# A change to a kernel

A Trainium2 kernel in Tile. Each change is traced through the code before it is run; then its result is given, and at the end why.

## The inputs

From the reference program:

~~~python
D_MODEL = 1024
BATCH = 1
SEQ = 512
DEPTH = 2
MEM_LEN = 256
GRID_W = 64
CHUNK = 128
Q_BLOCK = 128
EPS = 1e-6
GM_GROUPS = 4
GM_GROUP_DIM = 128
GM_WIDTH = GM_GROUPS * GM_GROUP_DIM
HEAD_DIM = 64
N_Q_HEADS = 8
N_KV_HEADS = 2
Q_PER_KV = N_Q_HEADS // N_KV_HEADS
ATT_WIDTH = N_Q_HEADS * HEAD_DIM
KV_WIDTH = N_KV_HEADS * HEAD_DIM
ROPE_THETA = 10000.0
MIX_WIDTH = GM_WIDTH + ATT_WIDTH
IN_WIDTH = 2 * GM_WIDTH + ATT_WIDTH + 2 * KV_WIDTH
SPLITS = (GM_WIDTH, 2 * GM_WIDTH, 2 * GM_WIDTH + ATT_WIDTH, 2 * GM_WIDTH + ATT_WIDTH + KV_WIDTH)
X_HEADS = 4
X_HEAD_DIM = D_MODEL // X_HEADS
N_EXPERTS = 16
EC_FACTOR = 2
EXPERT_FF = 1024
kernel_name = 'hybrid_gmlp_gqa_ec_encoder'
_drawn_inputs = setup_inputs
def setup_inputs(seed: int = 0) -> dict:
    key = jax.random.key(seed)
    ks = jax.random.split(key, 24)
    def nrm(k, shape, scale):
        return jax.random.normal(k, shape, jnp.float32) * scale
    def gain(k, shape):
        return 1.0 + 0.05 * jax.random.normal(k, shape, jnp.float32)
    L, D = DEPTH, D_MODEL
    return {
        'x': nrm(ks[0], (BATCH, SEQ, D), 1.0),
        'mem': nrm(ks[1], (BATCH, MEM_LEN, D), 1.0),
        'mix_norm_g': gain(ks[2], (L, D)),
        'w_in': nrm(ks[3], (L, D, IN_WIDTH), D ** -0.5),
        'gm_v_norm_g': gain(ks[4], (L, GM_WIDTH)),
        'gm_w_s': nrm(ks[5], (L, GM_GROUPS, CHUNK, CHUNK), CHUNK ** -0.5),
        'gm_b_s': gain(ks[6], (L, GM_GROUPS, CHUNK)),
        'q_norm_g': gain(ks[7], (L, HEAD_DIM)),
        'k_norm_g': gain(ks[8], (L, HEAD_DIM)),
        'branch_norm_g': gain(ks[9], (L, 2, GM_WIDTH)),
        'w_out': nrm(ks[10], (L, MIX_WIDTH, D), MIX_WIDTH ** -0.5),
        'xattn_norm_g': gain(ks[11], (L, D)),
        'mem_norm_g': gain(ks[12], (D,)),
        'xattn_w_q': nrm(ks[13], (L, D, D), D ** -0.5),
        'xattn_w_kv': nrm(ks[14], (L, D, 2 * D), D ** -0.5),
        'xattn_w_o': nrm(ks[15], (L, D, D), D ** -0.5),
        'ffn_norm_g': gain(ks[16], (L, D)),
        'w_router': nrm(ks[17], (L, D, N_EXPERTS), D ** -0.5),
        'w_gate': nrm(ks[18], (L, N_EXPERTS, D, EXPERT_FF), D ** -0.5),
        'w_up': nrm(ks[19], (L, N_EXPERTS, D, EXPERT_FF), D ** -0.5),
        'w_down': nrm(ks[20], (L, N_EXPERTS, EXPERT_FF, D), EXPERT_FF ** -0.5),
        'final_norm_g': gain(ks[21], (D,)),
    }
def setup_inputs(seed=0):
    import zlib
    import numpy as np
    out = dict(_drawn_inputs(seed))
    spreads = {}
    factors = {'xattn_norm_g': 5.971, 'mem_norm_g': 5.861, 'ffn_norm_g': 2.703}
    for name, (base, spread) in spreads.items():
        noise = np.random.default_rng([zlib.crc32(name.encode()), seed]).standard_normal(out[name].shape)
        drawn = base * np.exp(spread * noise) if base else spread * noise
        out[name] = jnp.asarray(drawn.astype(out[name].dtype))
    for name, factor in factors.items():
        out[name] = (out[name] * factor).astype(out[name].dtype)
    return out
~~~

## The kernel

This version passes the check below.

~~~python
import math
from contextlib import ExitStack
import numpy as np
import concourse.bass as bass
import concourse.mybir as mybir
F32 = mybir.dt.float32
F32R = mybir.dt.float32r
U32 = mybir.dt.uint32
I32 = mybir.dt.int32
BF16 = mybir.dt.bfloat16
AF = mybir.ActivationFunctionType
ALU = mybir.AluOpType
AX = mybir.AxisListType
PSUM = bass.MemoryType.PSUM
P = 128
D = 1024
S = 512
L = 2
M = 256
TT = S // P
KD = D // P
NE = 16
CAP = 64
FF = 1024
NH = 8
EPS = 1e-6
def build(tc, a, out):
    nc = tc.nc
    es = ExitStack()
    ent = es.enter_context
    def pool(stack, name, bufs=1, **kw):
        return stack.enter_context(tc.tile_pool(name=name, bufs=bufs, reuse_waits="tile", **kw))
    base = pool(es, "base")
    wk = pool(es, "wk", 2)
    RD, RM = 3, (11, 15)
    ring = [None]
    ps = ent(tc.tile_pool(name="ps", bufs=4, space=PSUM))
    def bank(tag):
        return ps.tile([P, 512], F32, name=tag, tag=tag, bufs=4)
    def slot(shape, dt, nm):
        return ring[0].tile(shape, dt, name=nm, tag="w")
    def load(src, b, c):
        t = slot([P, b, c], F32, "w")
        nc.sync.dma_start(t, src)
        return t
    def split_ps(p, hi, lo, col=None):
        if col is None:
            nc.scalar.activation(hi, p, AF.Copy)
            nc.vector.tensor_tensor(lo, p, hi.bitcast(F32), op=ALU.subtract)
        else:
            nc.scalar.activation(hi, p, AF.Copy, scale=col)
            nc.vector.scalar_tensor_tensor(lo, p, col, hi.bitcast(F32), op0=ALU.mult, op1=ALU.subtract)
    def mm3(o, lh, ll, rh, rl, start, stop):
        nc.tensor.matmul(o, lh, rh, start=start, stop=False)
        nc.tensor.matmul(o, lh, rl, start=False, stop=False)
        nc.tensor.matmul(o, ll, rh, start=False, stop=stop)
    def sumsq(dst, src, n):
        j = wk.tile([P, 1024], BF16, name="junk", tag="junk", bufs=1)
        nc.scalar.activation(j[:, 0:n], src, AF.Square, accum_out=dst)
    def rstd_from(dst, ssq, n):
        sh = list(ssq.shape)
        w = 1
        for d in sh[1:]:
            w *= d
        v = wk.tile(sh, F32, name="nv", tag=f"nv{w}")
        t = wk.tile(sh, F32, name="nt", tag=f"nt{w}")
        vec = nc.vector
        vec.tensor_scalar(v, ssq, 1.0 / n, EPS, op0=ALU.mult, op1=ALU.add)
        y = dst.bitcast(I32)
        vec.tensor_scalar(y, v.bitcast(I32), 1, None, op0=ALU.arith_shift_right)
        vec.tensor_scalar(y, y, -1, 0x5F3759DF, op0=ALU.mult, op1=ALU.add)
        vec.tensor_scalar(v, v, -0.5, None, op0=ALU.mult)
        for _ in range(3):
            vec.tensor_tensor(t, dst, dst, op=ALU.mult)
            vec.tensor_tensor(t, t, v, op=ALU.mult)
            vec.scalar_tensor_tensor(dst, t, 1.5, dst, op0=ALU.add, op1=ALU.mult)
    def x_stats():
        return (wk.tile([P, TT], F32, name="ssq_x", tag="ssq_x"), wk.tile([P, TT], F32, name="r_x", tag="r_x"))
    def tsl(t):
        return slice(t * P, (t + 1) * P)
    def nosync(after, before, why):
        tc.add_manual_dep(after.ins, before.ins.name,
                          mybir.DependencyInfo(mybir.DependencyClass.NoSync, mybir.DependencyReason.DATA), reason=why)
    x = base.tile([P, TT, D], F32, name="x")
    xin = a["x"].rearrange("(t p) d -> p t d", p=P)
    for t in range(TT):
        nc.sync.dma_start(x[:, t], xin[:, t])
    ident = base.tile([P, P], F32, name="ident")
    nc.scalar.dma_start(ident, a["cst"][:, 0:P])
    cols = base.tile([P, 80], F32, name="cols")
    nc.scalar.dma_start(cols, a["cols"])
    wrt = base.tile([P, L, KD, NE], F32, name="wrt")
    nc.scalar.dma_start(wrt, a["wrt"])
    ones = base.tile([P, 1], F32, name="ones")
    nc.vector.memset(ones, 1.0)
    C_MIX, C_XAT, C_FFN, C_BR, C_MEM, C_BS = 0, 16, 32, 48, 64, 72
    def col(base_, l, k):
        return cols[:, base_ + l * 8 + k:base_ + l * 8 + k + 1]
    nc.gpsimd.tensor_tensor(wrt, wrt, cols[:, C_FFN:C_FFN + 16].rearrange("p (l k) -> p l k", l=L)[:, :, :, None]
                            .broadcast_to([P, L, KD, NE]), op=ALU.mult)
    def x_transposed(hs, t):
        for half in range(2):
            p = bank("m")
            for kk in range(4):
                k = half * 4 + kk
                nc.tensor.transpose(p[:, tsl(kk)], x[:, t, tsl(k)], ident)
            p3 = p.rearrange("p (k s) -> p k s", k=4)
            split_ps(p3, hs[half][0][:, :, tsl(t)], hs[half][1][:, :, tsl(t)])
    def aT_tiles(aTp):
        return [(aTp.tile([P, 4, S], F32R, name="ah", tag="aT"), aTp.tile([P, 4, S], F32R, name="al", tag="aT"))
                for _ in range(2)]
    def stream(wp, src, c0, width, gain=None):
        kp = 2048 // width
        n = 512 // width
        v = src.rearrange("(k p) c -> p k c", p=P)
        nk = v.shape[1]
        for k0 in range(0, nk, kp):
            wt = load(v[:, k0:k0 + kp, c0:c0 + width], kp, width)
            yield from split_w(wp, wt, k0, gain)
    def split_sb(src, hi, lo, eng):
        nc.scalar.activation(hi, src, AF.Copy)
        eng.tensor_tensor(lo, src, hi.bitcast(F32), op=ALU.subtract)
    def split_w(wp, wt, k0, gain=None, eng=None):
        kp, width = wt.shape[1], wt.shape[2]
        n = 512 // width
        for s0 in range(0, kp, n):
            hi = wp.tile([P, n, width], F32R, name="wh", tag="wh")
            lo = wp.tile([P, n, width], F32R, name="wl", tag="wl")
            for i in range(n):
                if eng is not None:
                    split_sb(wt[:, s0 + i], hi[:, i], lo[:, i], eng)
                else:
                    split_ps(wt[:, s0 + i], hi[:, i], lo[:, i],
                             None if gain is None else col(gain[0], gain[1], k0 + s0 + i))
            yield [(k0 + s0 + i, hi[:, i], lo[:, i]) for i in range(n)]
    def tok_group(wp, tag, aT, src, c0, width, evac, gain=None, post=None):
        banks = [bank(tag) for _ in range(TT)]
        nk = src.shape[0] // P
        def mm(part, t):
            for k, wh, wl in part:
                h, lo = aT[k // 4]
                mm3(banks[t][:, 0:width], h[:, k % 4, tsl(t)], lo[:, k % 4, tsl(t)], wh, wl, k == 0, k == nk - 1)
        held = []
        for part in stream(wp, src, c0, width, gain):
            if post is not None and part[-1][0] >= nk - 2 * len(part):
                held += part
                if part[-1][0] < nk - 1:
                    continue
                part = held
                for t in range(TT + 1):
                    if t < TT:
                        mm(part, t)
                        evac(t, banks[t][:, 0:width])
                    if t > 0:
                        post(t - 1)
                return
            for one in part:
                for t in range(TT):
                    mm([one], t)
        for t in range(TT):
            evac(t, banks[t][:, 0:width])
    kvs = ExitStack()
    KV = None
    mem_src = a["mem"].rearrange("(t p) d -> p t d", p=P)
    def kv_tiles():
        return KV.tile([P, KD, M], F32, name="KT"), KV.tile([P, 2, D], F32, name="V")
    rm = base.tile([P, 2], F32, name="rm")
    def mem_transposed(mem, mTh, mTl, tmp=None):
        if tmp is None:
            ssm = wk.tile([P, 2], F32, name="ssm")
            for t in range(2):
                sumsq(ssm[:, t:t + 1], mem[:, t], D)
            rstd_from(rm, ssm, D)
        for t in range(2):
            nc.gpsimd.tensor_scalar(mem[:, t], mem[:, t], rm[:, t:t + 1], None, op0=ALU.mult)
        for k2 in range(KD // 2):
            p = bank("m")
            for i in range(2):
                for t in range(2):
                    nc.tensor.transpose(p[:, tsl(i * 2 + t)], mem[:, t, tsl(2 * k2 + i)], ident)
            for i in range(2):
                k = 2 * k2 + i
                ps_ = p[:, i * M:(i + 1) * M]
                if tmp is None:
                    split_ps(ps_, mTh[:, k], mTl[:, k], col(C_MEM, 0, k))
                else:
                    raw = tmp.tile([P, M], F32, name="mraw")
                    nc.scalar.activation(raw, ps_, AF.Copy, scale=col(C_MEM, 0, k))
                    split_sb(raw, mTh[:, k], mTl[:, k], nc.gpsimd)
    def kv_stream(wp, l, q):
        return stream(wp, a["xattn_w_kv"][l], q * 512, 512)
    def k_group(wp, n, mTs, KT, parts):
        ac = [bank("acc") for _ in range(4)]
        for part in parts:
            for k, wh, wl in part:
                for c in range(4):
                    mm3(ac[c][:, 0:M], wh[:, tsl(c)], wl[:, tsl(c)], mTs[0][:, k], mTs[1][:, k], k == 0, k == KD - 1)
        for c in range(4):
            nc.scalar.copy(KT[:, n * 4 + c], ac[c][:, 0:M])
    def v_group(wp, n, mTs, V, parts):
        ac = [bank("acc") for _ in range(2)]
        for part in parts:
            for k, wh, wl in part:
                for c in range(2):
                    mm3(ac[c], mTs[0][:, k, tsl(c)], mTs[1][:, k, tsl(c)], wh, wl, k == 0, k == KD - 1)
        for c in range(2):
            nc.scalar.copy(V[:, c, n * 512:(n + 1) * 512], ac[c])
    for l in range(L):
        dense = ExitStack()
        wp = pool(dense, f"wp{l}", 3)
        aTp = pool(dense, f"aT{l}", 4)
        s2 = ExitStack()
        if l == 0:
            KV = pool(kvs, "kv", side="right")
        ring[0] = pool(s2, f"ringd{l}", RD, side="right")
        atp = pool(s2, f"atp{l}", 2)
        s1 = ExitStack()
        at = pool(s1, f"at{l}")
        hT = aT_tiles(aTp)
        ssq, rx = x_stats()
        for t in range(TT):
            sumsq(ssq[:, t:t + 1], x[:, t], D)
            x_transposed(hT, t)
        rstd_from(rx, ssq, D)
        rows = at.tile([P, 768], F32, name="rows")
        nc.sync.dma_start(rows, a["rows"][:, l])
        wsT = at.tile([P, 4, P], F32, name="wsT")
        nc.sync.dma_start(wsT, a["wsT"][:, l * 4:(l + 1) * 4])
        rp = at.tile([P, 2, 2, TT, 64], F32, name="rp")
        for i in range(2):
            nc.sync.dma_start(rp[:, i], a["rope"])
        for i in range(2):
            for j in range(2):
                o0 = 512 + (2 * i + j) * 64
                nc.gpsimd.tensor_tensor(rp[:, i, j], rp[:, i, j],
                                        rows[:, None, o0:o0 + 64].broadcast_to([P, TT, 64]), op=ALU.mult)
        w_in = a["w_in"][l]
        gmix = (C_MIX, l)
        qd = at.tile([P, TT, 8, 2, 64], F32, name="qd", tag="qd")
        kd = at.tile([P, TT, 2, 2, 64], F32, name="kd")
        vv = at.tile([P, TT, P], F32, name="vv")
        sq = wk.tile([P, TT, 10], F32, name="sq")
        def qk_in(src, dst, nh, ssq, r):
            s3 = src.rearrange("p (h d) -> p h d", h=nh)
            j = at.tile([P, 8, 64], F32, name="rj", tag="rj", bufs=2)[:, 0:nh]
            nc.scalar.activation(j, s3, AF.Square, scale=r)
            nc.vector.tensor_scalar(dst[:, :, 0], s3, r, None, op0=ALU.mult)
            nc.vector.tensor_reduce(ssq, j, axis=AX.X, op=ALU.add)
        def rope(dst, nh, i, t):
            t1 = at.tile([P, 8, 64], F32, name="rt", tag="rj", bufs=2)[:, 0:nh]
            s = dst[:, :, 0]
            s4 = s.rearrange("p h (i two) -> p h i two", two=2)
            t4 = t1.rearrange("p h (i two) -> p h i two", two=2)
            st4 = rp[:, i, 1, t].rearrange("p (i two) -> p i two", two=2)
            for o in range(2):
                nc.gpsimd.tensor_tensor(t4[:, :, :, o], s4[:, :, :, 1 - o],
                                        st4[:, None, :, o].broadcast_to([P, nh, 32]), op=ALU.mult)
            nc.vector.tensor_tensor(s, s, rp[:, i, 0, t][:, None, :].broadcast_to([P, nh, 64]), op=ALU.mult)
            nc.gpsimd.tensor_tensor(dst[:, :, 1], s, t1, op=ALU.add)
            nc.vector.tensor_tensor(s, s, t1, op=ALU.add)
        def kv_evac(t, b):
            qk_in(b[:, 0:P], kd[:, t], 2, sq[:, t, 8:10], rx[:, t:t + 1])
            nc.scalar.activation(vv[:, t], b[:, P:M], AF.Copy, scale=rx[:, t:t + 1])
        tok_group(wp, "m", hT, w_in, 1536, 256, kv_evac, gmix)
        rk = wk.tile([P, TT, 2], F32, name="rk")
        rstd_from(rk, sq[:, :, 8:10], 64)
        for t in range(TT):
            nc.vector.tensor_tensor(kd[:, t, :, 0], kd[:, t, :, 0],
                                    rk[:, t][:, :, None].broadcast_to([P, 2, 64]), op=ALU.mult)
            rope(kd[:, t], 2, 1, t)
        ks = []
        for h in range(2):
            p = bank("m")
            for t in range(TT):
                nc.tensor.transpose(p[:, tsl(t)], kd[:, t, h].rearrange("p two d -> p (two d)"), ident)
            kh = at.tile([P, S], F32R, name="kh", bufs=2)
            kl = at.tile([P, S], F32R, name="kl", bufs=2)
            split_ps(p, kh, kl)
            ks.append((kh, kl))
        tok_group(wp, "acc", hT, w_in, 1024, 512,
                  lambda t, b: qk_in(b, qd[:, t], 8, sq[:, t, 0:8], rx[:, t:t + 1]), gmix,
                  post=lambda t: rope(qd[:, t], 8, 0, t))
        qsc = wk.tile([P, TT, 8], F32, name="qsc")
        rstd_from(qsc, sq[:, :, 0:8], 64)
        nqsc = wk.tile([P, TT, 8], F32, name="nqsc")
        nc.vector.tensor_scalar(nqsc, qsc, -0.125, None, op0=ALU.mult)
        nc.vector.tensor_scalar(qsc, qsc, 0.125, None, op0=ALU.mult)
        ath = atp.tile([P, 4, S], F32R, name="ath", tag="a2")
        atl = atp.tile([P, 4, S], F32R, name="atl", tag="a2")
        sqs = at.tile([P, S], F32, name="sqs")
        last_exp = [None]
        def q_stack(h):
            p = bank("m")
            for t in range(TT):
                nc.tensor.transpose(p[:, tsl(t)], qd[:, t, h].rearrange("p two d -> p (two d)"), ident)
            qs = at.tile([P, S], F32R, name="qs", bufs=2)
            nc.scalar.activation(qs, p, AF.Copy)
            nc.vector.tensor_tensor(qs[64:128], p[64:128], qs[64:128].bitcast(F32), op=ALU.subtract)
            return qs
        def probs(h, qs, t):
            kh, kl = ks[h // 4]
            s = bank("m")
            nc.tensor.matmul(s, qs[:, tsl(t)], kh, start=True, stop=False)
            nc.tensor.matmul(s, qs[:, tsl(t)], kl, start=False, stop=True)
            m = wk.tile([P, 1], F32, name="m", bufs=4)
            nc.vector.tensor_reduce(m, s, axis=AX.X, op=ALU.max)
            nb = wk.tile([P, 1], F32, name="nb", bufs=4)
            nc.vector.tensor_tensor(nb, m, nqsc[:, t, h:h + 1], op=ALU.mult)
            pt = at.tile([P, S], F32, name="P", bufs=7)
            rs = wk.tile([P, 1], F32, name="rs", bufs=4)
            last_exp[0] = nc.scalar.activation(pt, s, AF.Exp, bias=nb, scale=qsc[:, t, h:h + 1], accum_out=rs)
            ri = wk.tile([P, 1], F32, name="ri", bufs=4)
            nc.vector.reciprocal(ri, rs)
            nc.vector.tensor_scalar(pt, pt, ri, None, op0=ALU.mult)
            return pt
        def p_transposed(Ps, kt):
            p = bank("m")
            for t in range(TT):
                nc.tensor.transpose(p[:, tsl(t)], Ps[t][:, tsl(kt)], ident)
            o = at.tile([P, S], F32, name="PT", bufs=5)
            nc.scalar.copy(o, p)
            return o
        def pv_pair(hp, PTs):
            pv = bank("m")
            kvh = hp // 2
            for kt in range(TT):
                for i in range(2):
                    nc.tensor.matmul(pv[i * 64:(i + 1) * 64], vv[:, kt, kvh * 64:(kvh + 1) * 64], PTs[i][kt],
                                     start=kt == 0, stop=kt == TT - 1)
            if hp == 0:
                nc.scalar.activation(sqs, pv, AF.Square)
            else:
                sqt = at.tile([P, S], F32, name="sqt")
                nc.scalar.activation(sqt, pv, AF.Square)
                nc.gpsimd.tensor_tensor(sqs, sqs, sqt, op=ALU.add)
            split_ps(pv, ath[:, hp], atl[:, hp], col(C_BR, l, 4 + hp))
        prev, PTs = None, []
        for h in range(NH + 1):
            cur, PT = [], []
            qs = q_stack(h) if h < NH else None
            for t in range(TT):
                if h < NH:
                    cur.append(probs(h, qs, t))
                if h > 0:
                    PT.append(p_transposed(prev, t))
            if h > 0:
                PTs.append(PT)
                if h % 2 == 0:
                    pv_pair(h // 2 - 1, PTs[-2:])
            prev = cur
        last_exp = last_exp[0]
        v = at.tile([P, TT, S], F32, name="v")
        u = at.tile([P, TT, S], F32, name="u", tag="qd")
        ssv = wk.tile([P, TT], F32, name="ssv")
        tok_group(wp, "acc", hT, w_in, 512, 512,
                  lambda t, b: nc.vector.tensor_scalar(v[:, t], b, rx[:, t:t + 1], None, op0=ALU.mult), gmix)
        def gelu(dst, src, **kw):
            g = nc.scalar.activation(dst, src, AF.Gelu_apprx_tanh, **kw)
            nosync(g, last_exp, "one table switch")
        for t in range(TT):
            gelu(v[:, t], v[:, t])
            sumsq(ssv[:, t:t + 1], v[:, t], 512)
        tok_group(wp, "acc", hT, w_in, 0, 512, lambda t, b: gelu(u[:, t], b, scale=rx[:, t:t + 1]), gmix)
        rv = wk.tile([P, TT], F32, name="rv")
        rstd_from(rv, ssv, 512)
        for t in range(TT):
            nc.vector.scalar_tensor_tensor(v[:, t], v[:, t], rv[:, t:t + 1], rows[:, 0:512],
                                           op0=ALU.mult, op1=ALU.mult)
        r_at = wk.tile([P, TT], F32, name="r_at")
        pss = bank("m")
        for t in range(TT):
            nc.tensor.matmul(pss[:, t:t + 1], sqs[:, tsl(t)], ones, start=True, stop=True)
        rstd_from(r_at, pss[:, 0:TT], 512)
        def out_proj(tag, pair, r0, n, r, post=None):
            def evac(t, b):
                xs_ = x[:, t, n * 512:(n + 1) * 512]
                nc.vector.scalar_tensor_tensor(xs_, b, r[:, t:t + 1], xs_, op0=ALU.mult, op1=ALU.add)
            tok_group(wp, tag, [pair], a["w_out"][l][r0:r0 + 512], n * 512, 512, evac, post=post)
        ssg = wk.tile([P, TT], F32, name="ssg")
        r_gm = wk.tile([P, TT], F32, name="r_gm")
        gmh = aTp.tile([P, 4, S], F32R, name="gmh", tag="aT")
        gml = aTp.tile([P, 4, S], F32R, name="gml", tag="aT")
        for g in range(4):
            mx = bank("m")
            gs = tsl(g)
            nc.tensor.matmul(mx, wsT[:, g], v[:, :, gs], start=True, stop=True)
            nc.vector.scalar_tensor_tensor(u[:, :, gs], mx.rearrange("p (t c) -> p t c", t=TT),
                                           cols[:, C_BS + l * 4 + g:C_BS + l * 4 + g + 1], u[:, :, gs],
                                           op0=ALU.add, op1=ALU.mult)
        for g in range(4):
            p = bank("m")
            for t in range(TT):
                nc.tensor.transpose(p[:, tsl(t)], u[:, t, tsl(g)], ident)
            split_ps(p, gmh[:, g], gml[:, g], col(C_BR, l, g))
        for t in range(TT):
            sumsq(ssg[:, t:t + 1], u[:, t], 512)
        rstd_from(r_gm, ssg, 512)
        s1.close()
        out_proj("acc", (ath, atl), 512, 0, r_at)
        out_proj("acc", (ath, atl), 512, 1, r_at)
        if l == 0:
            mTs = [atp.tile([P, KD, M], F32R, name="mT", tag="a2") for _ in range(2)]
            mem_transposed(load(mem_src, 2, D), *mTs)
            KT, V = kv_tiles()
        out_proj("acc", (gmh, gml), 0, 0, r_gm)
        s3 = ExitStack()
        xb = pool(s3, f"xb{l}")
        hT = [(aTp.tile([P, 4, S], F32R, name="ah", tag="aT"), aTp.tile([P, 4, S], F32R, name="al", tag="aT")),
              (xb.tile([P, 4, S], F32R, name="ah1"), xb.tile([P, 4, S], F32R, name="al1"))]
        ssq, rx = x_stats()
        def x1_done(t):
            x_transposed(hT, t)
            sumsq(ssq[:, t:t + 1], x[:, t], D)
        out_proj("acc", (gmh, gml), 0, 1, r_gm, post=x1_done)
        rstd_from(rx, ssq, D)
        xsc = wk.tile([P, TT], F32, name="xsc")
        nc.vector.tensor_scalar(xsc, rx, 1.0 / 16.0, None, op0=ALU.mult)
        nxsc = wk.tile([P, TT], F32, name="nxsc")
        nc.vector.tensor_scalar(nxsc, rx, -1.0 / 16.0, None, op0=ALU.mult)
        if l == 0:
            for n in range(2):
                k_group(wp, n, mTs, KT, kv_stream(wp, 0, n))
        qh = xb.tile([P, KD, S], F32R, name="qh")
        ql = xb.tile([P, KD, S], F32R, name="ql")
        def q_group(n):
            ac = [bank("acc") for _ in range(4)]
            for part in stream(wp, a["xattn_w_q"][l], n * 512, 512, (C_XAT, l)):
                for k, wh, wl in part:
                    h, lo = hT[k // 4]
                    for c in range(4):
                        mm3(ac[c], wh[:, tsl(c)], wl[:, tsl(c)], h[:, k % 4], lo[:, k % 4], k == 0, k == KD - 1)
            for c in range(4):
                split_ps(ac[c], qh[:, n * 4 + c], ql[:, n * 4 + c])
        def scores(hp):
            Ps = []
            kk = []
            for i in range(2):
                h = 2 * hp + i
                hi = xb.tile([P, 2, M], F32R, name="kh", bufs=2)
                lo = xb.tile([P, 2, M], F32R, name="kl", bufs=2)
                split_ps(KT[:, 2 * h:2 * h + 2], hi, lo)
                kk.append((hi, lo))
            for t in range(TT):
                s = bank("m")
                for i in range(2):
                    h = 2 * hp + i
                    for c in range(2):
                        mm3(s[:, i * M:(i + 1) * M], qh[:, 2 * h + c, tsl(t)], ql[:, 2 * h + c, tsl(t)],
                            kk[i][0][:, c], kk[i][1][:, c], c == 0, c == 1)
                m = wk.tile([P, 2], F32, name="m2", bufs=4)
                nc.vector.tensor_reduce(m, s.rearrange("p (i m) -> p i m", i=2), axis=AX.X, op=ALU.max)
                nb = wk.tile([P, 2], F32, name="nb2", bufs=4)
                nc.vector.tensor_scalar(nb, m, nxsc[:, t:t + 1], None, op0=ALU.mult)
                pt = xb.tile([P, 2, M], F32, name="P", bufs=8)
                rs = wk.tile([P, 2], F32, name="rs2", bufs=4)
                for i in range(2):
                    nc.scalar.activation(pt[:, i], s[:, i * M:(i + 1) * M], AF.Exp, bias=nb[:, i:i + 1],
                                         scale=xsc[:, t:t + 1], accum_out=rs[:, i:i + 1])
                ri = wk.tile([P, 2], F32, name="ri2", bufs=4)
                nc.vector.reciprocal(ri, rs)
                for i in range(2):
                    nc.vector.tensor_scalar(pt[:, i], pt[:, i], ri[:, i:i + 1], None, op0=ALU.mult)
                Ps.append(pt)
            return Ps
        q_group(0)
        P0 = scores(0)
        q_group(1)
        P1 = scores(1)
        if l == 0:
            for n in range(2):
                v_group(wp, n, mTs, V, kv_stream(wp, 0, 2 + n))
        oT = []
        for hp, Ps in ((0, P0), (1, P1)):
            oh = aTp.tile([P, 4, S], F32R, name="oh", tag="aT")
            ol = aTp.tile([P, 4, S], F32R, name="ol", tag="aT")
            for i in range(2):
                h = 2 * hp + i
                Vh = xb.tile([P, 2, M], F32R, name="Vh", bufs=1)
                Vl = xb.tile([P, 2, M], F32R, name="Vl", bufs=1)
                split_ps(V[:, :, h * M:(h + 1) * M], Vh, Vl)
                PT = []
                for mt in range(2):
                    p = bank("m")
                    for t in range(TT):
                        nc.tensor.transpose(p[:, tsl(t)], Ps[t][:, i, tsl(mt)], ident)
                    ph = xb.tile([P, S], F32R, name="PTh", bufs=2)
                    pl = xb.tile([P, S], F32R, name="PTl", bufs=2)
                    split_ps(p, ph, pl)
                    PT.append((ph, pl))
                for c in range(2):
                    o = bank("acc")
                    for mt in range(2):
                        mm3(o, Vh[:, mt, tsl(c)], Vl[:, mt, tsl(c)], PT[mt][0], PT[mt][1], mt == 0, mt == 1)
                    split_ps(o, oh[:, 2 * i + c], ol[:, 2 * i + c])
            oT.append((oh, ol))
        s3.close()
        s2.close()
        if l == L - 1:
            kvs.close()
        rst = ExitStack()
        ring[0] = pool(rst, f"ringm{l}", RM[l], side="right")
        def o_evac(n):
            def f(t, b):
                xs_ = x[:, t, n * 512:(n + 1) * 512]
                nc.vector.tensor_tensor(xs_, b, xs_, op=ALU.add)
            return f
        tok_group(wp, "acc", oT, a["xattn_w_o"][l], 0, 512, o_evac(0))
        ssq, rx = x_stats()
        plg = bank("m")
        xt2 = pool(dense, f"x2t{l}")
        pos = (0, 2, 1, 3)
        def x2_done(t):
            x2t = xt2.tile([P, KD, P], F32, name="x2t")
            for half in range(2):
                p = bank("m")
                for kk in range(4):
                    nc.tensor.transpose(p[:, tsl(kk)], x[:, t, tsl(half * 4 + kk)], ident)
                cp = nc.scalar.copy if half == 0 else nc.vector.tensor_copy
                cp(x2t[:, half * 4:half * 4 + 4], p.rearrange("p (k s) -> p k s", k=4))
            j = pos[t]
            sumsq(ssq[:, j:j + 1], x[:, t], D)
            for k in range(KD):
                nc.tensor.matmul(plg[:, j * NE:(j + 1) * NE], x2t[:, k], wrt[:, l, k], start=k == 0, stop=k == KD - 1)
        tok_group(wp, "acc", oT, a["xattn_w_o"][l], 512, 512, o_evac(1), post=x2_done)
        dense.close()
        mo = ExitStack()
        kv_next = l + 1 < L
        if kv_next:
            wp2 = pool(mo, "wp_kv", 3)
            mem = load(mem_src, 2, D)
            mTs = [slot([P, KD, M], F32R, "mT") for _ in range(2)]
            wkv = a["xattn_w_kv"][l + 1].rearrange("(k p) c -> p k c", p=P)
            kvw = [[(k0, load(wkv[:, k0:k0 + 4, n * 512:(n + 1) * 512], 4, 512)) for k0 in (0, 4)] for n in range(3)]
        mp = pool(mo, f"mo{l}")
        iota = mp.tile([P, 513], F32, name="iota")
        nc.scalar.dma_start(iota, a["cst"][:, P:P + 513])
        gx = mp.tile([P, 8], F32, name="gx")
        ix = mp.tile([P, 8], F32, name="ix")
        rstd_from(rx, ssq, D)
        lg = mp.tile([P, TT, NE], F32, name="lg")
        sm = wk.tile([P, TT], F32, name="sm")
        def bc(v):
            return v[:, :, None].broadcast_to([P, TT, NE])
        nc.vector.tensor_tensor(lg, plg[:, 0:TT * NE].rearrange("p (t e) -> p t e", t=TT), bc(rx), op=ALU.mult)
        nc.vector.tensor_reduce(sm, lg, axis=AX.X, op=ALU.max)
        nc.vector.tensor_tensor(lg, lg, bc(sm), op=ALU.subtract)
        nc.scalar.activation(lg, lg, AF.Exp)
        nc.vector.tensor_reduce(sm, lg, axis=AX.X, op=ALU.add)
        nc.vector.reciprocal(sm, sm)
        nc.vector.tensor_tensor(lg, lg, bc(sm), op=ALU.mult)
        H = S // 2
        affT = mp.tile([2 * NE, H], F32, name="affT")
        pT = bank("m")
        for b in range(2):
            nc.tensor.transpose(pT[0:2 * NE, tsl(b)], lg[:, 2 * b:2 * b + 2].rearrange("p a e -> p (a e)"), ident)
        nc.vector.tensor_copy(affT, pT[0:2 * NE, 0:H])
        vals = mp.tile([2 * NE, CAP], F32, name="vals")
        idx = mp.tile([2 * NE, CAP], U32, name="idx")
        for r in range(CAP // 8):
            rs_ = slice(r * 8, (r + 1) * 8)
            nc.vector.max(vals[:, rs_], affT)
            nc.vector.max_index(idx[:, rs_], vals[:, rs_], affT)
            if r + 1 < CAP // 8:
                nc.vector.match_replace(affT, vals[:, rs_], affT, -1.0)
        vi = mp.tile([2 * NE, 2, 2, 2, CAP], F32, name="vi")
        for e in range(2):
            for rev in range(2):
                st = -1 if rev else 1
                nc.vector.tensor_copy(vi[:, 0, rev, e], vals[:, ::st])
                nc.vector.tensor_scalar(vi[:, 1, rev, e], idx[:, ::st], iota[0:2 * NE, 512:513], None, op0=ALU.add)
        pt = bank("m")
        for i in range(2):
            for rev in range(2):
                o0 = (2 * i + rev) * 2 * NE
                nc.tensor.transpose(pt[:, o0:o0 + 2 * NE], vi[:, i, rev].rearrange("p two s -> p (two s)"),
                                    ident[0:2 * NE, 0:2 * NE])
        ms = mp.tile([P, 4, 2, 8, 2], F32, name="ms")
        nc.vector.tensor_copy(ms, pt[:, 0:P].rearrange("p (f a j e) -> p f a j e", f=4, a=2, j=8))
        mk = mp.tile([P, 8, 2], F32, name="mk")
        va, vb, ia, ib = ms[:, 0, 0], ms[:, 1, 1], ms[:, 2, 0], ms[:, 3, 1]
        nc.vector.tensor_tensor(mk, va, vb, op=ALU.is_ge)
        nc.vector.tensor_tensor(ia, ia, ib, op=ALU.subtract)
        nc.vector.tensor_tensor(ia, ia, mk, op=ALU.mult)
        for e in range(2):
            sl = slice(e * 64, (e + 1) * 64)
            nc.vector.tensor_tensor(ix[sl], ia[sl, :, e], ib[sl, :, e], op=ALU.add)
        for e in range(2):
            sl = slice(e * 64, (e + 1) * 64)
            nc.vector.tensor_tensor(gx[sl], va[sl, :, e], vb[sl, :, e], op=ALU.max)
        wg_, wu_, wd_ = a["w_gate"][l], a["w_up"][l], a["w_down"][l]
        def wload(src, e, k0):
            return load(src[e].rearrange("(k p) c -> p k c", p=P)[:, k0:k0 + 2], 2, D)
        def one_hot(pr):
            o = mp.tile([P, S], F32R, name="oS", bufs=2)
            nc.vector.tensor_scalar(o, iota[:, 0:512], ix[:, pr:pr + 1], None, op0=ALU.is_equal)
            return o
        rsl = mp.tile([P, 8], F32, name="rsl")
        def gather(prs, src):
            n = len(prs)
            oG = mp.tile([P, TT, n, P], F32R, name="oG", tag="oG")
            xT = mp.tile([P, KD, n, P], F32, name="xT", tag="xT")
            p1 = bank("m")
            for i, pr in enumerate(prs):
                o = one_hot(pr)
                p = bank("m")
                for t in range(TT):
                    nc.tensor.transpose(p[:, tsl(t)], o[:, tsl(t)].bitcast(F32), ident)
                nc.scalar.copy(oG[:, :, i], p.rearrange("p (t s) -> p t s", t=TT))
            for i, pr in enumerate(prs):
                for t in range(TT):
                    j = pos[t]
                    nc.tensor.matmul(p1[:, i:i + 1], oG[:, t, i].bitcast(F32), rx[:, j:j + 1], start=t == 0, stop=t == TT - 1)
            nc.vector.tensor_copy(rsl[:, prs[0]:prs[0] + n], p1[:, 0:n])
            def step(k):
                xkh = mp.tile([P, TT, P], F32R, name="xkh", bufs=2)
                xkl = mp.tile([P, TT, P], F32R, name="xkl", bufs=2)
                nc.scalar.activation(xkh, src[:, :, tsl(k)], AF.Copy)
                (nc.vector if pr == 0 else nc.gpsimd).tensor_tensor(xkl, src[:, :, tsl(k)], xkh.bitcast(F32), op=ALU.subtract)
                p = bank("m")
                w = n * P
                for t in range(TT):
                    for i, hsrc in enumerate((xkh, xkl)):
                        nc.tensor.matmul(p[:, 0:w], hsrc[:, t], oG[:, t].rearrange("p i s -> p (i s)"),
                                         start=(t == 0 and i == 0), stop=(t == TT - 1 and i == 1))
                nc.scalar.activation(xT[:, k], p[:, 0:w].rearrange("p (i s) -> p i s", i=n), AF.Copy, scale=col(C_FFN, l, k))
            return xT, step
        def kv_split(ws):
            for k0, wt in ws:
                yield from split_w(wp2, wt, k0, eng=nc.gpsimd)
        if kv_next:
            mem_transposed(mem, *mTs, tmp=wp2)
            KT, V = kv_tiles()
            for n in range(2):
                k_group(wp2, n, mTs, KT, kv_split(kvw[n]))
            v_group(wp2, 0, mTs, V, kv_split(kvw[2]))
        xs = mp.tile([P, TT, D], F32, name="xs")
        for t in range(TT):
            nc.scalar.copy(xs[:, t], x[:, t])
        groups = [[0], [1, 2], [3, 4], [5, 6], [7]]
        where = {pr: (g, i) for g, prs in enumerate(groups) for i, pr in enumerate(prs)}
        xT, step = gather(groups[0], x)
        step(0)
        for pr in range(NE // 2):
            ee = (2 * pr, 2 * pr + 1)
            g, i2 = where[pr]
            rs1 = rsl[:, pr:pr + 1]
            accs = [[bank("acc") for _ in range(2)] for _ in range(2)]
            for k0 in range(0, KD, 2):
                ws = {}
                for e in range(2):
                    for gi, src in enumerate((wg_, wu_)):
                        ws[gi, e] = wload(src, ee[e], k0)
                for kk in range(2):
                    k = k0 + kk
                    if pr == 0 and k + 1 < KD:
                        step(k + 1)
                    for gi in range(2):
                        for n in range(2):
                            for e in range(2):
                                nc.tensor.matmul(accs[gi][n][e * 64:(e + 1) * 64], xT[:, k, i2, e * 64:(e + 1) * 64],
                                                 ws[gi, e][:, kk, n * 512:(n + 1) * 512], start=k == 0, stop=k == KD - 1)
            if pr == groups[g][-1] and g + 1 < len(groups):
                xT, step = gather(groups[g + 1], xs)
                for k in range(KD):
                    step(k)
            hs = mp.tile([P, 2, 512], F32, name="hs")
            hTt = mp.tile([P, 8, P], F32, name="hTt")
            for n in range(2):
                nc.scalar.activation(hs[:, n], accs[0][n], AF.Silu, scale=rs1)
                nc.vector.scalar_tensor_tensor(hs[:, n], accs[1][n], rs1, hs[:, n], op0=ALU.mult, op1=ALU.mult)
                p = bank("m")
                for j in range(4):
                    nc.tensor.transpose(p[:, tsl(j)], hs[:, n, tsl(j)], ident)
                nc.vector.tensor_copy(hTt[:, n * 4:(n + 1) * 4], p.rearrange("p (j s) -> p j s", j=4))
            if pr == 0 and kv_next:
                v_group(wp2, 1, mTs, V, kv_split([(k0, load(wkv[:, k0:k0 + 4, 3 * 512:2048], 4, 512)) for k0 in (0, 4)]))
            ys = [bank("acc") for _ in range(2)]
            for k0 in range(0, KD, 2):
                wd = [wload(wd_, ee[e], k0) for e in range(2)]
                for kk in range(2):
                    k = k0 + kk
                    for n in range(2):
                        for e in range(2):
                            nc.tensor.matmul(ys[n][e * 64:(e + 1) * 64], hTt[:, k, e * 64:(e + 1) * 64],
                                             wd[e][:, kk, n * 512:(n + 1) * 512], start=k == 0, stop=k == KD - 1)
            yy = []
            oS = one_hot(pr)
            for n in range(2):
                yh = mp.tile([P, 512], F32R, name="yh", bufs=2)
                yl = mp.tile([P, 512], F32R, name="yl", bufs=2)
                split_ps(ys[n], yh, yl, gx[:, pr:pr + 1])
                yy.append((yh, yl))
            for t in range(TT):
                for n in range(2):
                    o = bank("m")
                    nc.tensor.matmul(o, oS[:, tsl(t)], yy[n][0], start=True, stop=False)
                    nc.tensor.matmul(o, oS[:, tsl(t)], yy[n][1], start=False, stop=True)
                    xs_ = x[:, t, n * 512:(n + 1) * 512]
                    nc.vector.tensor_tensor(xs_, o, xs_, op=ALU.add)
        mo.close()
        rst.close()
    fin = ExitStack()
    fp = pool(fin, "fin", 2)
    fg = fp.tile([P, D], F32, name="fg", bufs=1)
    nc.scalar.dma_start(fg, a["fg"])
    ssq, rx = x_stats()
    for t in range(TT):
        sumsq(ssq[:, t:t + 1], x[:, t], D)
    rstd_from(rx, ssq, D)
    for t in range(TT):
        o = fp.tile([P, D], F32, name="o")
        nc.vector.scalar_tensor_tensor(o, x[:, t], rx[:, t:t + 1], fg, op0=ALU.mult, op1=ALU.mult)
        nc.sync.dma_start(out.rearrange("(t p) d -> p t d", p=P)[:, t], o)
    fin.close()
    es.close()
_BIG = ("w_in", "w_out", "xattn_w_q", "xattn_w_kv", "xattn_w_o", "w_gate", "w_up", "w_down")
def host_arrays(inp):
    f = np.float32
    g = {k: np.asarray(v) for k, v in inp.items()}
    arr = {k: np.ascontiguousarray(g[k]) for k in _BIG}
    arr["x"] = np.ascontiguousarray(g["x"].reshape(S, D))
    arr["mem"] = np.ascontiguousarray(g["mem"].reshape(M, D))
    def cols(v):
        return v.reshape(-1, P).T
    arr["cols"] = np.ascontiguousarray(np.concatenate(
        [cols(g["mix_norm_g"]), cols(g["xattn_norm_g"]), cols(g["ffn_norm_g"]), cols(g["branch_norm_g"]),
         cols(g["mem_norm_g"]), cols(g["gm_b_s"])], axis=1))
    qk = []
    for l in range(L):
        for v in (g["q_norm_g"][l], g["k_norm_g"][l]):
            qk += [v, v.reshape(32, 2)[:, ::-1].reshape(64)]
    row = np.stack([np.concatenate([g["gm_v_norm_g"][l]] + qk[4 * l:4 * l + 4]) for l in range(L)])
    arr["rows"] = np.ascontiguousarray(np.broadcast_to(row, (P,) + row.shape))
    arr["fg"] = np.ascontiguousarray(np.broadcast_to(g["final_norm_g"], (P, D)))
    arr["wsT"] = np.ascontiguousarray(g["gm_w_s"].transpose(3, 0, 1, 2).reshape(P, L * 4, P))
    arr["wrt"] = np.ascontiguousarray(g["w_router"].reshape(L, KD, P, NE).transpose(2, 0, 1, 3))
    t = np.arange(S)
    fr = np.exp((-math.log(10000.0) * np.arange(16, dtype=f) / f(16)).astype(f)).astype(f)
    ang = np.concatenate([(t // 64).astype(f)[:, None] * fr, (t % 64).astype(f)[:, None] * fr], axis=1)
    c, s = np.cos(ang).astype(f), np.sin(ang).astype(f)
    c2 = np.repeat(c, 2, axis=1)
    s2 = np.stack([-s, s], axis=-1).reshape(S, 64)
    rope = np.stack([c2, s2]).reshape(2, TT, P, 64).transpose(2, 0, 1, 3)
    arr["rope"] = np.ascontiguousarray(rope.astype(f))
    cst = np.zeros((P, 641), f)
    cst[:, 0:128] = np.eye(P, dtype=f)
    cst[:, 128:640] = np.arange(512, dtype=f)
    cst[NE:, 640] = S // 2
    arr["cst"] = cst
    return arr
def kernel(**inputs):
    import concourse.bacc as bacc
    import concourse.tile as tile
    from concourse.bass_utils import run_bass_kernel_spmd
    arr = host_arrays(inputs)
    nc = bacc.Bacc("TRN2", target_bir_lowering=False, num_devices=1)
    a = {k: nc.dram_tensor("i_" + k, v.shape, mybir.dt.from_np(v.dtype), kind="ExternalInput").ap()
         for k, v in arr.items()}
    out = nc.dram_tensor("o_x", (S, D), F32, kind="ExternalOutput").ap()
    with tile.TileContext(nc) as tc:
        build(tc, a, out)
    r = run_bass_kernel_spmd(nc, [{"i_" + k: v for k, v in arr.items()}], core_ids=[0])
    return r.results[0]["o_x"].reshape(1, S, D)
~~~

## The check

Each version is built for the chip and then run in the instruction-level simulator with its race detector on. The run must end, and the outputs must be finite and agree with the reference within bounds. A version can fail by a data race, a semaphore race, a deadlock, NaN or inf, wrong values, a read of memory that it has not written, or a refusal by the build. The simulator fills memory that was never written with NaN and refuses most reads of bytes that still belong to an earlier tile. Tile gives a tile its slot at its first write; tiles of one tag take their slots in the order in which the code first writes them, while other ready work may be reordered; a deadlock over slots is found when the kernel is built.

## Change 1, to the kernel above

~~~diff
--- before.py
+++ after.py
@@ -36,7 +36,11 @@
     ring = [None]
     ps = ent(tc.tile_pool(name="ps", bufs=4, space=PSUM))
     def bank(tag):
-        return ps.tile([P, 512], F32, name=tag, tag=tag, bufs=4)
+        return ps.tile([P, 512], F32, name=tag, tag=tag, bufs=4 if tag == "acc" else 2)
+    turn = [0]
+    def bank2():
+        turn[0] ^= 1
+        return bank("ms"[turn[0]])
     def slot(shape, dt, nm):
         return ring[0].tile(shape, dt, name=nm, tag="w")
     def load(src, b, c):
@@ -100,7 +104,7 @@
                             .broadcast_to([P, L, KD, NE]), op=ALU.mult)
     def x_transposed(hs, t):
         for half in range(2):
-            p = bank("m")
+            p = bank2()
             for kk in range(4):
                 k = half * 4 + kk
                 nc.tensor.transpose(p[:, tsl(kk)], x[:, t, tsl(k)], ident)
@@ -134,7 +138,7 @@
                              None if gain is None else col(gain[0], gain[1], k0 + s0 + i))
             yield [(k0 + s0 + i, hi[:, i], lo[:, i]) for i in range(n)]
     def tok_group(wp, tag, aT, src, c0, width, evac, gain=None, post=None):
-        banks = [bank(tag) for _ in range(TT)]
+        banks = [bank(tag) if tag else bank2() for _ in range(TT)]
         nk = src.shape[0] // P
         def mm(part, t):
             for k, wh, wl in part:
@@ -174,7 +178,7 @@
         for t in range(2):
             nc.gpsimd.tensor_scalar(mem[:, t], mem[:, t], rm[:, t:t + 1], None, op0=ALU.mult)
         for k2 in range(KD // 2):
-            p = bank("m")
+            p = bank2() if tmp is None else bank("acc")
             for i in range(2):
                 for t in range(2):
                     nc.tensor.transpose(p[:, tsl(i * 2 + t)], mem[:, t, tsl(2 * k2 + i)], ident)
@@ -261,7 +265,7 @@
         def kv_evac(t, b):
             qk_in(b[:, 0:P], kd[:, t], 2, sq[:, t, 8:10], rx[:, t:t + 1])
             nc.scalar.activation(vv[:, t], b[:, P:M], AF.Copy, scale=rx[:, t:t + 1])
-        tok_group(wp, "m", hT, w_in, 1536, 256, kv_evac, gmix)
+        tok_group(wp, None, hT, w_in, 1536, 256, kv_evac, gmix)
         rk = wk.tile([P, TT, 2], F32, name="rk")
         rstd_from(rk, sq[:, :, 8:10], 64)
         for t in range(TT):
@@ -299,7 +303,7 @@
             return qs
         def probs(h, qs, t):
             kh, kl = ks[h // 4]
-            s = bank("m")
+            s = bank("s")
             nc.tensor.matmul(s, qs[:, tsl(t)], kh, start=True, stop=False)
             nc.tensor.matmul(s, qs[:, tsl(t)], kl, start=False, stop=True)
             m = wk.tile([P, 1], F32, name="m", bufs=4)
@@ -317,37 +321,40 @@
             p = bank("m")
             for t in range(TT):
                 nc.tensor.transpose(p[:, tsl(t)], Ps[t][:, tsl(kt)], ident)
-            o = at.tile([P, S], F32, name="PT", bufs=5)
+            o = at.tile([P, S], F32, name="PT", bufs=6)
             nc.scalar.copy(o, p)
             return o
-        def pv_pair(hp, PTs):
-            pv = bank("m")
+        def pv_step(pv, hp, kt, pair):
             kvh = hp // 2
-            for kt in range(TT):
-                for i in range(2):
-                    nc.tensor.matmul(pv[i * 64:(i + 1) * 64], vv[:, kt, kvh * 64:(kvh + 1) * 64], PTs[i][kt],
-                                     start=kt == 0, stop=kt == TT - 1)
+            for i in range(2):
+                nc.tensor.matmul(pv[i * 64:(i + 1) * 64], vv[:, kt, kvh * 64:(kvh + 1) * 64], pair[i],
+                                 start=kt == 0, stop=kt == TT - 1)
+        def pv_out(pv, hp):
             if hp == 0:
                 nc.scalar.activation(sqs, pv, AF.Square)
             else:
-                sqt = at.tile([P, S], F32, name="sqt")
+                sqt = at.tile([P, S], F32, name="sqt", tag="rj", bufs=2)
                 nc.scalar.activation(sqt, pv, AF.Square)
                 nc.gpsimd.tensor_tensor(sqs, sqs, sqt, op=ALU.add)
             split_ps(pv, ath[:, hp], atl[:, hp], col(C_BR, l, 4 + hp))
-        prev, PTs = None, []
+        even, prev, qs = [], None, q_stack(0)
         for h in range(NH + 1):
-            cur, PT = [], []
-            qs = q_stack(h) if h < NH else None
+            cur, PT, nqs = [], [], None
+            hp = (h - 1) // 2
+            if h > 0 and h % 2 == 0:
+                pv = bank("m")
             for t in range(TT):
                 if h < NH:
                     cur.append(probs(h, qs, t))
+                if t == 1 and h + 1 < NH:
+                    nqs = q_stack(h + 1)
                 if h > 0:
                     PT.append(p_transposed(prev, t))
-            if h > 0:
-                PTs.append(PT)
-                if h % 2 == 0:
-                    pv_pair(h // 2 - 1, PTs[-2:])
-            prev = cur
+                    if h % 2 == 0:
+                        pv_step(pv, hp, t, (even[t], PT[t]))
+            if h % 2 == 0 and h > 0:
+                pv_out(pv, hp)
+            even, prev, qs = PT, cur, nqs
         last_exp = last_exp[0]
         v = at.tile([P, TT, S], F32, name="v")
         u = at.tile([P, TT, S], F32, name="u", tag="qd")
@@ -381,14 +388,14 @@
         gmh = aTp.tile([P, 4, S], F32R, name="gmh", tag="aT")
         gml = aTp.tile([P, 4, S], F32R, name="gml", tag="aT")
         for g in range(4):
-            mx = bank("m")
+            mx = bank2()
             gs = tsl(g)
             nc.tensor.matmul(mx, wsT[:, g], v[:, :, gs], start=True, stop=True)
             nc.vector.scalar_tensor_tensor(u[:, :, gs], mx.rearrange("p (t c) -> p t c", t=TT),
                                            cols[:, C_BS + l * 4 + g:C_BS + l * 4 + g + 1], u[:, :, gs],
                                            op0=ALU.add, op1=ALU.mult)
         for g in range(4):
-            p = bank("m")
+            p = bank2()
             for t in range(TT):
                 nc.tensor.transpose(p[:, tsl(t)], u[:, t, tsl(g)], ident)
             split_ps(p, gmh[:, g], gml[:, g], col(C_BR, l, g))
@@ -432,8 +439,7 @@
             for c in range(4):
                 split_ps(ac[c], qh[:, n * 4 + c], ql[:, n * 4 + c])
         def scores(hp):
-            Ps = []
-            kk = []
+            Ps, kk = [], []
             for i in range(2):
                 h = 2 * hp + i
                 hi = xb.tile([P, 2, M], F32R, name="kh", bufs=2)
@@ -441,7 +447,7 @@
                 split_ps(KT[:, 2 * h:2 * h + 2], hi, lo)
                 kk.append((hi, lo))
             for t in range(TT):
-                s = bank("m")
+                s = bank("s")
                 for i in range(2):
                     h = 2 * hp + i
                     for c in range(2):
@@ -506,13 +512,13 @@
             return f
         tok_group(wp, "acc", oT, a["xattn_w_o"][l], 0, 512, o_evac(0))
         ssq, rx = x_stats()
-        plg = bank("m")
+        plg = bank("s")
         xt2 = pool(dense, f"x2t{l}")
         pos = (0, 2, 1, 3)
         def x2_done(t):
             x2t = xt2.tile([P, KD, P], F32, name="x2t")
             for half in range(2):
-                p = bank("m")
+                p = bank2()
                 for kk in range(4):
                     nc.tensor.transpose(p[:, tsl(kk)], x[:, t, tsl(half * 4 + kk)], ident)
                 cp = nc.scalar.copy if half == 0 else nc.vector.tensor_copy
@@ -599,10 +605,10 @@
             n = len(prs)
             oG = mp.tile([P, TT, n, P], F32R, name="oG", tag="oG")
             xT = mp.tile([P, KD, n, P], F32, name="xT", tag="xT")
-            p1 = bank("m")
+            p1 = bank2()
             for i, pr in enumerate(prs):
                 o = one_hot(pr)
-                p = bank("m")
+                p = bank2()
                 for t in range(TT):
                     nc.tensor.transpose(p[:, tsl(t)], o[:, tsl(t)].bitcast(F32), ident)
                 nc.scalar.copy(oG[:, :, i], p.rearrange("p (t s) -> p t s", t=TT))
@@ -616,7 +622,7 @@
                 xkl = mp.tile([P, TT, P], F32R, name="xkl", bufs=2)
                 nc.scalar.activation(xkh, src[:, :, tsl(k)], AF.Copy)
                 (nc.vector if pr == 0 else nc.gpsimd).tensor_tensor(xkl, src[:, :, tsl(k)], xkh.bitcast(F32), op=ALU.subtract)
-                p = bank("m")
+                p = bank2()
                 w = n * P
                 for t in range(TT):
                     for i, hsrc in enumerate((xkh, xkl)):
@@ -668,7 +674,7 @@
             for n in range(2):
                 nc.scalar.activation(hs[:, n], accs[0][n], AF.Silu, scale=rs1)
                 nc.vector.scalar_tensor_tensor(hs[:, n], accs[1][n], rs1, hs[:, n], op0=ALU.mult, op1=ALU.mult)
-                p = bank("m")
+                p = bank2()
                 for j in range(4):
                     nc.tensor.transpose(p[:, tsl(j)], hs[:, n, tsl(j)], ident)
                 nc.vector.tensor_copy(hTt[:, n * 4:(n + 1) * 4], p.rearrange("p (j s) -> p j s", j=4))
@@ -692,7 +698,7 @@
                 yy.append((yh, yl))
             for t in range(TT):
                 for n in range(2):
-                    o = bank("m")
+                    o = bank2()
                     nc.tensor.matmul(o, oS[:, tsl(t)], yy[n][0], start=True, stop=False)
                     nc.tensor.matmul(o, oS[:, tsl(t)], yy[n][1], start=False, stop=True)
                     xs_ = x[:, t, n * 512:(n + 1) * 512]
~~~

### Trace

1. Diff inventory, in order.
- `bank`: `acc` keeps 4 buffers, other tags get 2. New `bank2` alternates `s`, `m`, `s`, `m` through `turn`.
- `x_transposed`: `m` becomes `bank2`.
- `tok_group`: a `None` tag takes four `bank2` tiles.
- `mem_transposed`: `bank2` for layer 0's first use, `acc` for the `tmp` use.
- kv projection passes `None`.
- `probs`: `s`.
- `PT` bufs 5 to 6; `pv_pair` split into `pv_step` and `pv_out`; `sqt` moves to tag `rj`; the head loop prefetches `q_stack(h + 1)` at t == 1 and interleaves PV.
- Gating `mx`, `p`: `bank2`. Cross-attention `scores`: `s`. `plg`: `s`. `x2_done`, `gather` (`p1`, `p`, `step`), the hidden transposes and the scatter `o`: `bank2`.

2. PSUM total. The tags are `acc` 4, `m` 2, `s` 2. Each tile is [P, 512] F32, which is 2048 bytes, one bank; 8 banks against the 8 the Trainium skill gives. `"ms"[turn[0]]` yields only `m` or `s`, and the buffer count depends on the tag alone, so no tag appears with two counts.

3. Does `tok_group(wp, None, ...)` fit? `banks = [bank(tag) if tag else bank2() for _ in range(TT)]` gives two of each tag, all four open during the k loop. Both tags have exactly two slots. First writes run t = 0..3 at k = 0. Earlier holders are `x_transposed` tiles, freed by `split_ps`, which do not depend on these banks. The evacuation `kv_evac` needs `rx`, computed from SBUF only, and the next `bank("m")` (for `ks`) is after it. The four can be obtained and freed.

4. Head loop by hand, indices. Before it, `qs = q_stack(0)`. h = 0: probs for head 0, `nqs` = head 1 at t = 1, no transposes; `even` = [], `prev` = head 0. h = 1: probs head 1, `nqs` = head 2, PT of head 0; no PV. h = 2: `hp = (2 - 1) // 2` = 0; `even` is head 0's PT, PT[t] is head 1's, so `(even[t], PT[t])` is the old `PTs[-2:]` pair. h = 4: hp = 1, heads 2 and 3, `kvh` = 0. h = 7: `h + 1 < NH` is false, `nqs` None. h = 8: no probs, so None is never read; hp = 3, heads 6 and 7, kvh = 1. The pairs and value columns match the previous code.

5. `qs` has bufs=2. Head h's `qs` is live to t = 3 while h + 1 is written at t = 1: two live. The slot comes from head h - 1, whose last matmul is `probs(h - 1, qs, 3)`, earlier in code. That matmul needs an `s` bank, freed by an earlier Exp.

6. Does tag `m` jam while `pv` is open? At h = 2 the first writes are p(kt 0), pv, q_stack(3), p(1), p(2), p(3). `pv` holds one slot to `pv_out`; the others pass in turn through the second. p(kt) is freed by `nc.scalar.copy(o, p)`, which needs a `PT` slot; the q_stack bank is freed by its copy and subtract, which need the `qs` slot of step 5. `pv_step` for kt needs only `even[kt]` and `PT[kt]`. Nothing in that chain needs a third `m` slot.

7. `PT` count. At h = 1 four tiles live. At h = 2, t = 0 the fifth is written, then `pv_step` retires even[0] and PT[0]; at t = 1 the live set is three old plus one new. Peak five, or six with one copy run ahead; 6 slots. At h = 3 four new tiles are written, with the last pair of h = 2 possibly not read yet: that is two plus four, six again, and those two are released by a `pv_step` that waits on no later tile.

8. Probability tiles: `bufs=7`, yet at t = 3 there are four `prev` and three `cur` before the fourth is written. Is this a slot cycle? The Exp of (h, 3) waits for prev[0], read by `p_transposed(prev, 3)`, which stands later in code. Does that transpose depend on the Exp? It needs `prev` (finished heads), an `m` bank and a `PT` slot; none comes from the blocked Exp. The blocked Exp holds an `s` bank, and `s` is no longer what the transposes use. On ScalarE the copy of p(3) is ready work that may be placed ahead of the blocked Exp. So the wait closes through tag `m`, and the next head's scores still have a second `s` slot.

9. `pv` accumulation. Two groups are open in one bank, on partitions 0-63 and 64-127. The Trainium skill's page on PSUM makes the clear of `first_mm` cover the bank times the written quadrants, so quadrants 0-1 and 2-3 do not disturb each other. Inserted transposes and score matmuls write other tiles, hence other banks. start at kt == 0 and stop at kt == 3 hold per i.

10. `sqt` in tag `rj`: [P, 512] F32 is 2048 bytes, equal to [P, 8, 64]. Tenants `rj` and `rt` belong to earlier projection and rope work, finished before heads can be transposed from `qd`. The Square writes it, the GpSimd add reads it, both SBUF for GpSimd. Space: one `PT` more is +2048 bytes, the separate `sqt` gone is -2048, net zero.

11. `plg = bank("s")` is first written in `x2_done(0)`, after both transposes. From then it holds one `s` slot until the `lg` multiply. Each `x2_done` takes one `s` and one `m` tile from `bank2`; the `s` one has the remaining slot and is freed by a copy into `x2t`. `x2t` has one buffer, freed by the `plg` matmuls of the previous t, which do not need new PSUM. The router's `pT` and `pt` use `m`; the first later `s` user is `gather`, after `plg` is read. The four column groups run one after another, each finished before the next start.

12. `gather` with n = 2. `p1` is taken first but written third: one-hot tiles take the other tag and then p1's tag, each released by a copy to `oG`; only then does `p1` take a slot, until the copy to `rsl`. `step` tiles are transient. The scatter and hidden transposes each hold one bank until a copy or add. With two slots per tag no pair deadlocks.

13. `mem_transposed(..., tmp=wp2)` uses `acc`. The earlier `acc` tenants are the output projection's, released by `o_evac`. Its four tiles are freed by copies into `mraw`, before `k_group` takes four `acc` tiles, then `v_group` two, then the experts' four. Order in code and order of need agree. Ring-slot order is untouched.

14. `scores` takes `s` while `q_group` takes `acc` and the later transposes take `m`. `mm3` groups for i = 0 and 1 run in sequence in one bank. `pss` on `m` comes after `pv` is done. GpSimd touches no PSUM in the new lines.

15. Weighing. No arithmetic changes; every new tag has a free slot on the traced paths, and head pairing holds. The riskiest new access is the long-lived `pv` in a two-slot `m` tag, closed by `nc.scalar.copy(o, p)` freeing the other slot for each transpose; next is the seven-slot `P` ring, closed by `p_transposed(prev, 3)` not depending on the blocked Exp. The forecast is a pass, with a slot deadlock as the remaining doubt.

Verdict before the run: it passes the check (chance of passing: 88 in 100).

### Result

The version passed the check.

## Why change 1 passed

A near version deadlocked:

~~~text
DeadlockException: Deadlock detected!
Tile m_840 (needed by I-841, InstMatmult from kernel.py::323) is waiting for a slot of tag 'm' (without tag= or offset=, a tile's tag is its name) of pool 'ps' (bufs=2); all of that tag's slots are held by m_800, m_820.
Tile PT_805 (needed by I-806, InstTensorCopy from kernel.py::325) is waiting for a slot of tag 'PT' (without tag= or offset=, a tile's tag is its name) of pool 'at0' (bufs=5); all of that tag's slots are held by PT_689, PT_717, PT_737, PT_757, PT_777.
[cut]
~~~

From that version to this one:

~~~diff
--- before.py
+++ after.py
@@ -322,24 +322,26 @@
             for t in range(TT):
                 nc.tensor.transpose(p[:, tsl(t)], Ps[t][:, tsl(kt)], ident)
-            o = at.tile([P, S], F32, name="PT", bufs=5)
+            o = at.tile([P, S], F32, name="PT", bufs=6)
             nc.scalar.copy(o, p)
             return o
-        def pv_pair(hp, PTs):
-            pv = bank("m")
+        def pv_step(pv, hp, kt, pair):
             kvh = hp // 2
-            for kt in range(TT):
-                for i in range(2):
-                    nc.tensor.matmul(pv[i * 64:(i + 1) * 64], vv[:, kt, kvh * 64:(kvh + 1) * 64], PTs[i][kt],
-                                     start=kt == 0, stop=kt == TT - 1)
+            for i in range(2):
+                nc.tensor.matmul(pv[i * 64:(i + 1) * 64], vv[:, kt, kvh * 64:(kvh + 1) * 64], pair[i],
+                                 start=kt == 0, stop=kt == TT - 1)
+        def pv_out(pv, hp):
             if hp == 0:
                 nc.scalar.activation(sqs, pv, AF.Square)
             else:
-                sqt = at.tile([P, S], F32, name="sqt")
+                sqt = at.tile([P, S], F32, name="sqt", tag="rj", bufs=2)
                 nc.scalar.activation(sqt, pv, AF.Square)
                 nc.gpsimd.tensor_tensor(sqs, sqs, sqt, op=ALU.add)
             split_ps(pv, ath[:, hp], atl[:, hp], col(C_BR, l, 4 + hp))
-        PTs, prev, qs = [], None, q_stack(0)
+        even, prev, qs = [], None, q_stack(0)
         for h in range(NH + 1):
             cur, PT, nqs = [], [], None
+            hp = (h - 1) // 2
+            if h > 0 and h % 2 == 0:
+                pv = bank("m")
             for t in range(TT):
                 if h < NH:
@@ -349,9 +351,9 @@
                 if h > 0:
                     PT.append(p_transposed(prev, t))
-            if h > 0:
-                PTs.append(PT)
-                if h % 2 == 0:
-                    pv_pair(h // 2 - 1, PTs[-2:])
-            prev, qs = cur, nqs
+                    if h % 2 == 0:
+                        pv_step(pv, hp, t, (even[t], PT[t]))
+            if h % 2 == 0 and h > 0:
+                pv_out(pv, hp)
+            even, prev, qs = PT, cur, nqs
         last_exp = last_exp[0]
         v = at.tile([P, TT, S], F32, name="v")
~~~

The riskiest place is the pair's `pv` bank in tag `m`, now two slots deep. `pv_step(pv, hp, t, (even[t], PT[t]))` keeps it right: it stands inside the `t` loop, so `pv` is first written after the transpose tile of kt 0, and each step retires one tile of each head. By hand at h = 2: four even tiles plus `PT[0]` make five of six; step 0 leaves three, and t = 1 adds one. A copy thus always finds a `PT` slot.

The near version read nothing until `pv_pair`, after all four transposes, so eight `PT` tiles were wanted from five slots. Its message fits: five `PT` tiles hold the tag, `PT_805` waits, `m_800` and `m_820` hold both `m` slots, and the transpose writing `m_840` waits. Likely these are kt 1, 2 and 3 of the odd head. `pv` comes after them in tag `m`, so the matmuls that would free `PT` slots cannot start.

The starting kernel also had `PT` with `bufs=5`, but four `m` slots: kt 1, 2, 3 and `pv` just fit. The deciding rule is first writes in code order within a tag, from the check's text; the message shows the held slots. Whether five `PT` slots would now suffice: not run.

On a chip. No chip run of this version is shown, and a pass in the simulator leaves that open.

The trace in hindsight. The forecast was right. Steps 6 and 7 decided it: `pv_step` retires `PT` tiles as it goes, with live sets 5, then 4, of 6, recounted.

Step 15 credits the wrong line: "closed by `nc.scalar.copy(o, p)`". The near version has that same copy, and the message shows it stuck as the instruction wanting `PT_805`; the closing line is the `pv_step` call.

Step 12: "only then does `p1` take a slot" is false for n = 2. The first `p1` matmul reads `oG[:, t, 0]`, so it needs only the first copy, and `p1`'s tag has a second slot.

Step 11: "which do not need new PSUM" is false for t = 0, whose first `plg` matmul takes `plg`'s `s` slot. That slot is the second of the tag, freed when the last `scores` tile is read, so no wait closes there.

The pass settles the slot doubts of steps 3, 8, 11 and 13 for the build.

To carry over. When a change cuts the slots of a PSUM tag, count the tiles of that tag first written before the consumer's own accumulator, and check that the copies draining them find destination slots without that consumer having run.
